# A change to a kernel

A Trainium2 kernel in raw Bass for eight cores. Each change is traced through the code before it is run; then its result is given, and at the end why.

## The inputs

From the reference program:

~~~python
D_MODEL = 1024
BATCH = 1
SEQ = 512
DEPTH = 1
N_ATTN_HEADS = 8
HEAD_DIM = 64
ATTN_WIDTH = N_ATTN_HEADS * HEAD_DIM
MOBA_BLOCK = 256
MOBA_TOPK = 3
MOBA_Q_BLOCK = 64
N_SGU_GROUPS = 8
SGU_GROUP_DIM = 64
SGU_WIDTH = N_SGU_GROUPS * SGU_GROUP_DIM
SGU_CHUNK = 128
D_FF = 2816
CONV_WIDTH = 3
N_MOD = 6
EPS = 1e-6
IN_WIDTH = 3 * ATTN_WIDTH + 2 * SGU_WIDTH + 2 * D_MODEL
kernel_name = 'hybrid_moba_gmlp_convffn_adaln'
_drawn_inputs = setup_inputs
def setup_inputs(seed: int = 0) -> dict:
    key = jax.random.key(seed)
    ks = jax.random.split(key, 18)
    def nrm(k, shape, scale):
        return jax.random.normal(k, shape, jnp.float32) * scale
    L = DEPTH
    return {
        'x': nrm(ks[0], (BATCH, SEQ, D_MODEL), 1.0),
        'c': nrm(ks[1], (BATCH, D_MODEL), 1.0),
        'w_mod': nrm(ks[2], (L, D_MODEL, N_MOD * D_MODEL), 0.5 * D_MODEL ** -0.5),
        'b_mod': nrm(ks[3], (L, N_MOD * D_MODEL), 0.02),
        'g_mix': 1.0 + nrm(ks[4], (L, D_MODEL), 0.05),
        'w_in': nrm(ks[5], (L, D_MODEL, IN_WIDTH), D_MODEL ** -0.5),
        'g_sgu': 1.0 + nrm(ks[6], (L, SGU_WIDTH), 0.05),
        'w_sgu_s': nrm(ks[7], (L, N_SGU_GROUPS, SGU_CHUNK, SGU_CHUNK), SGU_CHUNK ** -0.5),
        'b_sgu_s': 1.0 + nrm(ks[8], (L, N_SGU_GROUPS, SGU_CHUNK), 0.1),
        'w_attn_br': nrm(ks[9], (L, ATTN_WIDTH, D_MODEL), ATTN_WIDTH ** -0.5),
        'w_sgu_br': nrm(ks[10], (L, SGU_WIDTH, D_MODEL), SGU_WIDTH ** -0.5),
        'w_out': nrm(ks[11], (L, D_MODEL, D_MODEL), D_MODEL ** -0.5),
        'g_ffn': 1.0 + nrm(ks[12], (L, D_MODEL), 0.05),
        'w_up': nrm(ks[13], (L, D_MODEL, 2 * D_FF), D_MODEL ** -0.5),
        'w_conv': nrm(ks[14], (L, CONV_WIDTH, 2 * D_FF), CONV_WIDTH ** -0.5),
        'b_conv': nrm(ks[15], (L, 2 * D_FF), 0.02),
        'w_down': nrm(ks[16], (L, D_FF, D_MODEL), D_FF ** -0.5),
        'g_final': 1.0 + nrm(ks[17], (D_MODEL,), 0.05),
    }
def setup_inputs(seed=0):
    import zlib
    import numpy as np
    out = dict(_drawn_inputs(seed))
    spreads = {}
    factors = {'b_mod': 2.904,
     'g_mix': 6.102,
     'g_sgu': 8.0,
     'b_sgu_s': 5.113,
     'g_ffn': 4.069,
     'b_conv': 8.0}
    for name, (base, spread) in spreads.items():
        noise = np.random.default_rng([zlib.crc32(name.encode()), seed]).standard_normal(out[name].shape)
        drawn = base * np.exp(spread * noise) if base else spread * noise
        out[name] = jnp.asarray(drawn.astype(out[name].dtype))
    for name, factor in factors.items():
        out[name] = (out[name] * factor).astype(out[name].dtype)
    return out
~~~

## The kernel

This version passes the check below. Parts that the changes do not touch are left out, as marked.

~~~python
from contextlib import ExitStack
import concourse.bass as bass
from concourse import mybir
P = 128
CORES = 8
D_MODEL, SEQ, HEADS, HEAD_DIM = 1024, 512, 8, 64
WIDTH = HEADS * HEAD_DIM
GROUPS, CHUNK = 8, 128
D_FF = 2816
EPS = 1e-6
KC = D_MODEL // P
WC = WIDTH // P
FC = D_FF // P
TT = SEQ // P
OWN = SEQ // CORES
HALO = 2
ROWS = OWN + HALO
WINDOW = CHUNK + OWN
FIRST = WINDOW - ROWS
LATER = WINDOW - P
N = 512
MASKED = -3.0e38
TILE = 2 * N
BLOCKS = TILE // P
T_KV = 0
T_Q = T_KV + KC
T_VS = T_Q + WC
T_U = T_VS + KC // 2
T_GATES = T_U + WC
T_BRANCH = T_GATES + 2 * KC
T_OUT = T_BRANCH + 2 * KC // 2
T_UP = T_OUT + KC
UP_GROUPS = FC // 2
BEHIND = 2
UP_AT = [T_UP + 4 * g + 2 * max(0, g - BEHIND) for g in range(UP_GROUPS)]
DOWN_AT = [UP_AT[g + BEHIND] + 4 if g + BEHIND < UP_GROUPS else UP_AT[-1] + 6 + 2 * (g + BEHIND - UP_GROUPS)
           for g in range(UP_GROUPS)]
TILES = T_UP + 3 * FC
PAIR = 2
SLOTS = 16
UNDER_WAY = 5
SHIFT_M, SCALE_M, GATE_M, SHIFT_F, SCALE_F, GATE_F = (KC * n for n in range(6))
MODS = [at + k for k in range(KC) for at in (SCALE_M, SHIFT_M)]
MODS += [at + k for at in (GATE_M, SCALE_F, SHIFT_F, GATE_F) for k in range(KC)]
STREAM = []
late = iter(range(2 * KC, 6 * KC))
def more(*what, mods=0):
    STREAM.extend([*what, *(("mod", next(late)) for _ in range(mods))])
for k in range(KC):
    more(("mod", 2 * k), ("mod", 2 * k + 1), ("tile", T_KV + k), mods=2 * (k >= 2))
for t in range(T_Q, T_GATES):
    more(("tile", t), mods=(t - T_Q) % 3 == 2)
for t in range(T_GATES, T_BRANCH):
    more(("tile", t), mods=(t - T_GATES) % 2)
more(*(("tile", t) for t in range(T_BRANCH, T_UP)))
for g in range(UP_GROUPS):
    more(*(("tile", t) for t in range(UP_AT[g], UP_AT[g] + 4)), mods=2 * (g < 4))
    if g >= BEHIND:
        more(("tile", DOWN_AT[g - BEHIND]), ("tile", DOWN_AT[g - BEHIND] + 1))
more(*(("tile", t) for t in range(DOWN_AT[-BEHIND], TILES)))
assert len(STREAM) == TILES + len(MODS) and len(MODS) == 6 * KC and len(STREAM) % PAIR == 0
PLACE = {what: n for n, what in enumerate(STREAM)}
UP_BANKS = (0, 1, 6, 7)
OUT_BANKS = (2, 3, 7)
DOWN_BANK, OWN_BANK, GATE_BANK, GAIN_BANK = 2, 3, 4, 5
LAST = 2
LAST_BANKS = (GATE_BANK, GAIN_BANK, 0)
PARTS = [slice(0, N // 2), slice(N // 2, 3 * N // 4), slice(3 * N // 4, N)]
HALVES = [slice(n * N // 2, (n + 1) * N // 2) for n in range(2)]
C_BMOD = 0
C_GMIX = C_BMOD + 6 * KC
C_GFFN = C_GMIX + KC
C_WCONV = C_GFFN + KC
C_BCONV = C_WCONV + 3 * 2 * FC
C_GSGU = C_BCONV + 2 * FC
C_GFINAL = C_GSGU + WC
C_KEEP = C_GFINAL + KC
C_ROW = C_KEEP + 1
N_COLS = C_ROW + 1
F32 = mybir.dt.float32
ALU = mybir.AluOpType
ACT = mybir.ActivationFunctionType
def decoder_slice(nc, xT, cols_in, c_in, stream, w_near, w_far, few_in, out):
    with ExitStack() as ctx:
        def sem(name):
            return ctx.enter_context(nc.semaphore(name))
        def sb(name, shape):
            return ctx.enter_context(nc.sbuf_tensor(name, shape, F32))
        ring = sb("ring", [P, SLOTS, PAIR * TILE])
        h = sb("h", [P, KC, SEQ])
        kT = sb("kT", [P, WC, SEQ])
        v = sb("v", [P, TT, WIDTH])
        vs = sb("vs", [P, 2, WIDTH])
        vs_squares = sb("vs_squares", [P, 2, WIDTH])
        spatial = sb("spatial", [P, 2, GROUPS + 1, ROWS])
        few = sb("few", [2, WC * ROWS + SEQ])
        half_of = sb("half_of", [2, P])
        bias = sb("bias", [P, WC, ROWS])
        mask = sb("mask", [ROWS, SEQ])
        c_act = sb("c_act", [P, D_MODEL])
        cols = sb("cols", [P, N_COLS])
        mod_sum = sb("mod_sum", [P, 6 * KC])
        mod = sb("mod", [P, 6 * KC])
        gain = sb("gain", [P, 2, KC])
        ident = sb("ident", [P, P])
        ones = sb("ones", [P, P])
        eps = sb("eps", [P, 1])
        small = sb("small", [P, 24])
        rstd = sb("rstd", [P, SEQ])
        own = sb("own", [P, KC, ROWS])
        own_squares = sb("own_squares", [P, KC, ROWS])
        own_rstd = sb("own_rstd", [P, 1, ROWS])
        qT = sb("qT", [P, WC, ROWS])
        u = sb("u", [P, WC, ROWS])
        mixed = sb("mixed", [P, WC, ROWS])
        gates = sb("gates", [P, 2 * KC, ROWS])
        probs = sb("probs", [ROWS, 2, SEQ])
        probsT = sb("probsT", [P, 2, TT, ROWS])
        attn = sb("attn", [P, WC, ROWS])
        merged = sb("merged", [P, KC, ROWS])
        h2 = sb("h2", [P, KC, ROWS])
        conv = sb("conv", [P, 3, 4, OWN])
        glu = sb("glu", [P, FC, OWN])
        pair = sb("pair", [P, P])
        bank = [ctx.enter_context(nc.psum_tensor(f"bank{n}", [P, N], F32)) for n in range(8)]
        def square(k):
            return (kT, v)[k // WC][:, k % WC]
        def turned(b):
            return bank[b][:, :WC * ROWS].rearrange("p (c r) -> p c r", r=ROWS)
        def out_bank(c):
            return bank[OUT_BANKS[c % 3]][:, :ROWS]
        diagonal = kT.rearrange("p c (n q) -> p (c n) q", q=P)
        own_tok, gate_tok, gain_tok, final = (v[:, n] for n in range(4))
        scaled = kT[:, 0]
        cols_landed = sem("cols_landed")
        c_landed = sem("c_landed")
        x_landed = [sem(f"x_landed{n}") for n in range(4)]
        sgu_landed = sem("sgu_landed")
        few_landed = sem("few_landed")
        few_spread = sem("few_spread")
        mask_built = sem("mask_built")
        bias_saved = sem("bias_saved")
        half_built = sem("half_built")
        landed = [sem(f"landed{n}") for n in range(SLOTS)]
        last_landed = [sem(f"last_landed{n}") for n in range(1 + len(PARTS))]
        out_landed = sem("out_landed")
        consts_built = sem("consts_built")
        dve_order = sem("dve_order")
        tile_done = sem("tile_done")
        mod_used = sem("mod_used")
        c_spread = sem("c_spread")
        c_ready = sem("c_ready")
        own_saved = sem("own_saved")
        squared = sem("squared")
        summed_four = sem("summed_four")
        squares_summed = sem("squares_summed")
        root_ready = sem("root_ready")
        normed = sem("normed")
        mod_ready = sem("mod_ready")
        h_ready = sem("h_ready")
        kv_done = sem("kv_done")
        k_ready = sem("k_ready")
        v_ready = sem("v_ready")
        qT_ready = sem("qT_ready")
        vs_ready = sem("vs_ready")
        vs_mean_ready = sem("vs_mean_ready")
        vs_root_ready = sem("vs_root_ready")
        vs_normed = sem("vs_normed")
        spatial_masked = sem("spatial_masked")
        u_ready = sem("u_ready")
        spatial_done = sem("spatial_done")
        gated = sem("gated")
        scores_done = sem("scores_done")
# ... lines 174 to 189 left out
        conv_begun = sem("conv_begun")
        conv_done = sem("conv_done")
        silu_done = sem("silu_done")
        glu_ready = sem("glu_ready")
        down_in = sem("down_in")
        pair_built = sem("pair_built")
        diagonal_ready = sem("diagonal_ready")
        spread_done = sem("spread_done")
        spread_saved = sem("spread_saved")
        summed_but_last = sem("summed_but_last")
        last_done = sem("last_done")
        rstd_ready = sem("rstd_ready")
        out_ready = [sem(f"out_ready{n}") for n in range(2)]
        def wait_landed(engine, what):
            entry = PLACE[what] // PAIR
            engine.wait_ge(landed[entry % SLOTS], 16 * (entry // SLOTS + 1))
        def wait_tiles(engine, t):
            engine.wait_ge(tile_done, t)
        def lies_at(what):
            place = PLACE[what]
            return ring[:, place // PAIR % SLOTS, place % PAIR * TILE:(place % PAIR + 1) * TILE]
        def tile_at(t):
            return lies_at(("tile", t))
        block = ctx.enter_context(nc.Block())
        @block.sync
        def _(sp):
            def load_x(n):
                chunks = slice(n * KC // 4, (n + 1) * KC // 4)
                sp.dma_start(h[:, chunks], xT[n]).then_inc(x_landed[n], 16)
            def load(entry):
                if entry >= SLOTS:
                    for of, m in STREAM[(entry - SLOTS) * PAIR:(entry - SLOTS + 1) * PAIR]:
                        sp.wait_ge(mod_used if of == "mod" else tile_done, m + 1)
                if entry >= UNDER_WAY:
                    sp.wait_ge(landed[(entry - UNDER_WAY) % SLOTS], 16 * ((entry - UNDER_WAY) // SLOTS + 1))
                slot = entry % SLOTS
                if entry < len(STREAM) // PAIR - 1:
                    sp.dma_start(ring[:, slot], stream[:, entry]).then_inc(landed[slot], 16)
                else:
                    for n, part in enumerate((slice(0, TILE), *(slice(TILE + 2 * p.start, TILE + 2 * p.stop) for p in PARTS))):
                        sp.dma_start(ring[:, slot, part], stream[:, entry, part]).then_inc(last_landed[n], 16)
            sp.dma_start(c_act[:1], c_in).then_inc(c_landed, 16)
            for n in range(4):
                load_x(n)
            sp.dma_start(cols[:], cols_in).then_inc(cols_landed, 16)
            for entry in range(len(STREAM) // PAIR):
                if entry == PLACE["tile", T_Q] // PAIR:
                    sp.dma_start(spatial[:, 0], w_near).then_inc(sgu_landed, 16)
                    sp.dma_start(spatial[:LATER, 1], w_far).then_inc(sgu_landed, 16)
                    sp.dma_start(few[:], few_in).then_inc(few_landed, 16)
                load(entry)
            for n in range(2):
                sp.wait_ge(out_ready[n], 1)
                sp.dma_start(out[:, HALVES[n]], final[:, HALVES[n]]).then_inc(out_landed, 16)
            sp.wait_ge(out_landed, 32)
        @block.gpsimd
        def _(pool):
            pool.memset(eps[:], EPS).then_inc(consts_built, 1)
            pool.memset(ones[:], 1.0).then_inc(consts_built, 1)
            pool.wait_ge(consts_built, 2)
            pool.affine_select(out=ident[:], in_=ones[:], compare_op=ALU.is_equal, fill=0.0, base=0,
                               pattern=[[-1, P]], channel_multiplier=1).then_inc(consts_built, 1)
            for n in range(4):
                pool.wait_ge(x_landed[n], 16)
            pool.tensor_copy(own[:], h[:, :, FIRST:WINDOW]).then_inc(own_saved, 1)
            pool.wait_ge(consts_built, 3)
            for n, source in enumerate((ident, pair)):
                if n:
                    pool.wait_ge(pair_built, n)
                pool.affine_select(out=pair[:], in_=source[:], compare_op=ALU.not_equal, fill=1.0, base=OWN * (1 - 2 * n),
                                   pattern=[[-1, P]], channel_multiplier=1).then_inc(pair_built, 1)
            halves_at = dict(pattern=[[1, P]], fill=0.0, compare_op=ALU.is_ge)
            pool.affine_select(out=half_of[:], in_=ones[:2], base=0, channel_multiplier=-(P // 2), **halves_at).then_inc(half_built, 1)
            pool.wait_ge(half_built, 1)
            halves_at = dict(pattern=[[-1, P]], fill=0.0, compare_op=ALU.is_ge)
            pool.affine_select(out=half_of[:], in_=half_of[:], base=P // 2 - 1, channel_multiplier=P // 2, **halves_at) \
                .then_inc(half_built, 1)
            pool.wait_ge(cols_landed, 16)
            for of, (source, at) in enumerate(((cols, C_GFINAL), (mod, GATE_F))):
                pool.wait_ge(mod_ready, KC + 2 + of)
                for c in range(KC):
                    pool.tensor_scalar(diagonal[:, of * KC + c], ident[:], source[:, at + c:at + c + 1], None, ALU.mult) \
                        .then_inc(diagonal_ready, 1)
        @block.scalar
        def _(act):
            for k in range(0, KC, 2):
                act.wait_ge(x_landed[k // 2], 16)
                act.activation(square(k), h[:, k], ACT.Square).then_inc(squared, 1)
                if k >= WC:
                    n = (k - WC) // 2
                    act.wait_ge(c_spread, n + 1)
                    act.activation(c_act[:, n * N:(n + 1) * N], bank[1 + n][:], ACT.Silu).then_inc(c_ready, 1)
            act.wait_ge(squares_summed, 1)
            act.wait_ge(consts_built, 1)
            act.activation(rstd[:], bank[0][:], ACT.Sqrt, scale=1.0 / D_MODEL, bias=eps[:]).then_inc(root_ready, 1)
            for k in range(KC):
                act.wait_ge(normed, k + 1)
                act.wait_ge(mod_ready, k + 1)
                act.activation(h[:, k], h[:, k], ACT.Identity, scale=gain[:, 0, k:k + 1],
                               bias=mod[:, SHIFT_M + k:SHIFT_M + k + 1]).then_inc(h_ready, 1)
            for c in range(WC):
                act.wait_ge(kv_done, c + 1)
                act.copy(kT[:, c], bank[c][:]).then_inc(k_ready, 1)
            act.wait_ge(few_spread, 2)
            act.copy(bias[:], turned(1)).then_inc(bias_saved, 1)
            wait_tiles(act, T_VS)
            act.activation(qT[:], turned(2), ACT.Copy, scale=HEAD_DIM ** -0.5).then_inc(qT_ready, 1)
            wait_tiles(act, T_U)
            act.activation(vs[:, 0], bank[4][:], ACT.Gelu_apprx_tanh).then_inc(vs_ready, 1)
            act.activation(vs[:LATER, 1], bank[5][:LATER], ACT.Gelu_apprx_tanh).then_inc(vs_ready, 1)
            wait_tiles(act, T_GATES)
            act.activation(u[:], turned(6), ACT.Gelu_apprx_tanh).then_inc(u_ready, 1)
            act.wait_ge(vs_mean_ready, 1)
            act.activation(small[:, 4:6], small[:, 2:4], ACT.Sqrt).then_inc(vs_root_ready, 1)
            for i in range(1 + WC):
                if i:
                    for e in range(2):
                        act.wait_ge(probs_turned, 2 * (i - 1) + e + 1)
                        if i > 1:
                            act.wait_ge(heads_done, i - 1)
                        act.copy(probsT[:, e], turned(2 + e)).then_inc(probsT_ready, 1)
                    wait_tiles(act, T_GATES + WC * i)
                    act.activation(gates[:, (i - 1) * WC:i * WC], turned(4 + (i - 1) % 2), ACT.Tanh, scale=0.5) \
                        .then_inc(gate_ready, 1)
                if i < WC:
                    for e in range(2):
                        act.wait_ge(scores_masked, 2 * i + e + 1)
                        act.activation(probs[:, e], probs[:, e], ACT.Exp, scale=-1.0, bias=small[:ROWS, 8 + e:9 + e],
                                       accum_out=small[:ROWS, 10 + e:11 + e]).then_inc(exp_done, 1)
            act.wait_ge(heads_done, WC)
            act.copy(attn[:], turned(7)).then_inc(attn_ready, 1)
            def load_root():
                act.activation(small[:1, 19:20], eps[:1], ACT.Sqrt)
            load_root()
            for c in range(KC):
                act.wait_ge(mixed_in, c + 1)
                act.activation(own_squares[:, c], own[:, c], ACT.Square).then_inc(own_squared, 1)
            act.wait_ge(own_summed, 1)
            act.activation(own_rstd[:, 0], bank[5][:, :ROWS], ACT.Sqrt, scale=1.0 / D_MODEL, bias=eps[:]) \
                .then_inc(own_root_ready, 1)
            act.wait_ge(own_scaled, 2)
            act.wait_ge(mod_ready, KC + 2)
            for k in range(WC, KC):
                act.activation(h2[:, k], h2[:, k], ACT.Identity, scale=gain[:, 1, k:k + 1],
                               bias=mod[:, SHIFT_F + k:SHIFT_F + k + 1]).then_inc(h2_begun, 1)
            def begin_conv(g):
                wait_tiles(act, UP_AT[g] + 4)
                if g >= 3:
                    act.wait_ge(glu_ready, g - 2)
                for j in range(4):
                    at = 2 * g + j % 2 + j // 2 * FC
                    act.activation(conv[:, g % 3, j], turned(UP_BANKS[g % 4])[:, j, HALO:], ACT.Identity,
                                   scale=cols[:, C_WCONV + 2 * 2 * FC + at:C_WCONV + 2 * 2 * FC + at + 1],
                                   bias=cols[:, C_BCONV + at:C_BCONV + at + 1]).then_inc(conv_begun, 1)
            def silu(g):
                act.wait_ge(conv_done, g + 1)
                act.activation(conv[:, g % 3, :2], conv[:, g % 3, :2], ACT.Silu).then_inc(silu_done, 1)
            for g in range(UP_GROUPS + 1):
                if g < UP_GROUPS - 1:
# ... lines 349 to 353 left out
                for at, spread, to, b in ((5, KC, own_tok, OWN_BANK), (6, KC, gain_tok, GAIN_BANK), (9, 2 * KC, gate_tok, GATE_BANK)):
                    if g == at:
                        act.wait_ge(spread_done, spread)
                        act.copy(to, bank[b][:]).then_inc(spread_saved, 1)
            load_root()
            for n, part in enumerate(PARTS):
                act.wait_ge(down_in, n + 1)
                act.activation(vs_squares[:, 0, part], final[:, part], ACT.Square, accum_out=small[:, 12 + n:13 + n]) \
                    .then_inc(own_squared, 1)
            act.wait_ge(own_summed, 2)
            act.activation(small[:, 16:17], bank[OWN_BANK][:, :1], ACT.Sqrt, scale=1.0 / D_MODEL, bias=eps[:]) \
                .then_inc(own_root_ready, 1)
            act.wait_ge(rstd_ready, 1)
            act.activation(final[:, HALVES[1]], scaled[:, HALVES[1]], ACT.Copy, scale=small[:, 15:16]).then_inc(out_ready[1], 1)
        @block.vector
        def _(dve):
            order = [0]
            def then(ins):
                order[0] += 1
                ins.then_inc(dve_order, 1)
                dve.wait_ge(dve_order, order[0])
            summed = [0]
            def sum_mods(count):
                for i in range(summed[0], summed[0] + count):
                    wait_landed(dve, ("mod", i))
                    w = lies_at(("mod", i))
                    dve.tensor_tensor_reduce(w, w, c_act[:], 1.0, 0.0, ALU.mult, ALU.add, mod_sum[:, MODS[i]:MODS[i] + 1]) \
                        .then_inc(mod_used, 1)
                summed[0] += count
            def add_bias(at, width):
                dve.wait_ge(mod_used, summed[0])
                return dve.tensor_tensor(mod[:, at:at + width], mod_sum[:, at:at + width],
                                         cols[:, C_BMOD + at:C_BMOD + at + width], ALU.add)
            def find_gain(n, at, g_at, k, width):
                return dve.scalar_tensor_tensor(out=gain[:, n, k:k + width], in0=mod[:, at + k:at + k + width], scalar=1.0,
                                                in1=cols[:, g_at + k:g_at + k + width], op0=ALU.add, op1=ALU.mult)
            def early_mod(k):
                sum_mods(2)
                add_bias(SHIFT_M + k, 1)
                then(add_bias(SCALE_M + k, 1))
                find_gain(0, SCALE_M, C_GMIX, k, 1).then_inc(mod_ready, 1)
            for pair in range(KC // 2):
                k = 2 * pair
                dve.wait_ge(x_landed[pair], 16)
                then(dve.tensor_tensor(square(k + 1), h[:, k + 1], h[:, k + 1], ALU.mult))
                dve.wait_ge(squared, pair + 1)
                ins = dve.tensor_tensor(square(k), square(k), square(k + 1), ALU.add)
                if pair % 2:
                    then(ins)
                    dve.tensor_tensor(square(k - 2), square(k - 2), square(k), ALU.add).then_inc(summed_four, 1)
            dve.wait_ge(c_ready, 2)
            dve.wait_ge(cols_landed, 16)
            early_mod(0)
            dve.wait_ge(root_ready, 1)
            then(dve.reciprocal(rstd[:], rstd[:]))
            dve.wait_ge(own_saved, 1)
            for k in range(KC):
                dve.tensor_tensor(h[:, k], h[:, k], rstd[:], ALU.mult).then_inc(normed, 1)
                if k + 1 < KC:
                    early_mod(k + 1)
            sum_mods(12)
            for n in range(TT):
                if n < TT - 1:
                    dve.wait_ge(kv_done, WC + n + 1)
                else:
                    wait_tiles(dve, T_Q)
                dve.tensor_copy(v[:, n], bank[4 + n][:]).then_inc(v_ready, 1)
            sum_mods(4)
            dve.wait_ge(few_spread, 1)
            dve.tensor_scalar(mask[:], bank[0][:ROWS], cols[:ROWS, C_ROW:C_ROW + 1], MASKED, ALU.is_gt, ALU.mult) \
                .then_inc(mask_built, 1)
            dve.wait_ge(sgu_landed, 16 * 2)
            for n, rows in enumerate((P, LATER)):
                weights, counts = spatial[:rows, n, :GROUPS], spatial[:rows, n, GROUPS:]
                dve.tensor_tensor(weights, weights, counts.broadcast_to([rows, GROUPS, ROWS]), ALU.mult).then_inc(spatial_masked, 1)
            dve.wait_ge(mask_built, 1)
            def find_vs_mean():
                then(dve.memset(small[:, 0:2], 1.0))
                for n, rows in enumerate((P, LATER)):
                    dve.wait_ge(vs_ready, n + 1)
                    then(dve.tensor_tensor_reduce(vs_squares[:rows, n], vs[:rows, n], vs[:rows, n], 1.0, 0.0,
                                                  ALU.mult, ALU.add, small[:rows, n:n + 1]))
                dve.tensor_scalar(small[:, 2:4], small[:, 0:2], 1.0 / WIDTH, EPS, ALU.mult, ALU.add) \
                    .then_inc(vs_mean_ready, 1)
            def norm_vs():
                dve.wait_ge(vs_root_ready, 1)
                then(dve.reciprocal(small[:, 6:8], small[:, 4:6]))
                for n, rows in enumerate((P, LATER)):
                    dve.tensor_scalar(vs[:rows, n], vs[:rows, n], small[:rows, 6 + n:7 + n], None, ALU.mult) \
                        .then_inc(vs_normed, 1)
            def mask_scores(i):
                for e in range(2):
                    n = 2 * i + e
                    dve.wait_ge(scores_done, n + 1)
                    if i:
                        dve.wait_ge(probs_turned, n - 1)
                    dve.tensor_tensor_reduce(probs[:, e], bank[e][:ROWS], mask[:], -1.0, -MASKED, ALU.add, ALU.min,
                                             small[:ROWS, 8 + e:9 + e]).then_inc(scores_masked, 1)
            def norm_probs(i):
                for e in range(2):
                    dve.wait_ge(exp_done, 2 * i + e + 1)
                    then(dve.reciprocal(small[:ROWS, 20 + e:21 + e], small[:ROWS, 10 + e:11 + e]))
                    dve.tensor_scalar(probs[:, e], probs[:, e], small[:ROWS, 20 + e:21 + e], None, ALU.mult) \
                        .then_inc(probs_ready, 1)
            find_vs_mean()
            norm_vs()
            for i in range(WC):
                mask_scores(i)
                norm_probs(i)
                sum_mods(2)
                if i == 1:
                    dve.wait_ge(spatial_done, 1)
# ... lines 466 to 470 left out
                    then(ins)
                    dve.tensor_tensor(u[:], u[:], mixed[:], ALU.mult).then_inc(gated, 1)
            add_bias(SHIFT_F, KC).then_inc(mod_ready, 1)
            add_bias(GATE_M, KC)
# ... lines 475 to 483 left out
            for n in range(2):
                half = slice(n * WC, (n + 1) * WC)
                wait_tiles(dve, T_BRANCH + KC // 2 + 2 * (n + 1))
                then(dve.scalar_tensor_tensor(out=gates[:, half], in0=gates[:, half], scalar=1.0, in1=turned((4, 6)[n]),
                                              op0=ALU.add, op1=ALU.mult))
                dve.tensor_tensor(merged[:, half], merged[:, half], gates[:, half], ALU.add).then_inc(merged_ready, 1)
            for c in range(KC):
                wait_tiles(dve, T_OUT + c + 1)
                dve.scalar_tensor_tensor(out=own[:, c], in0=out_bank(c), scalar=mod[:, GATE_M + c:GATE_M + c + 1], in1=own[:, c],
                                         op0=ALU.mult, op1=ALU.add).then_inc(mixed_in, 1)
            dve.wait_ge(own_root_ready, 1)
            then(dve.reciprocal(own_rstd[:], own_rstd[:]))
# ... lines 496 to 510 left out
            def add_taps(g):
                for tap in (1, 0):
                    if tap:
                        dve.wait_ge(conv_begun, 4 * (g + 1))
                    for j in range(4):
                        at = C_WCONV + tap * 2 * FC + 2 * g + j % 2 + j // 2 * FC
                        ins = dve.scalar_tensor_tensor(out=conv[:, g % 3, j], in0=turned(UP_BANKS[g % 4])[:, j, tap:tap + OWN],
                                                       scalar=cols[:, at:at + 1], in1=conv[:, g % 3, j],
                                                       op0=ALU.mult, op1=ALU.add)
                        if tap and j == 3:
                            then(ins)
                ins.then_inc(conv_done, 1)
            def gate_glu(g):
                dve.wait_ge(silu_done, g + 1)
                dve.tensor_tensor(glu[:, 2 * g:2 * g + 2], conv[:, g % 3, :2], conv[:, g % 3, 2:], ALU.mult) \
                    .then_inc(glu_ready, 1)
            for g in range(UP_GROUPS + 1):
# ... lines 528 to 533 left out
                if g < 4:
                    sum_mods(2)
                    if g == 3:
                        add_bias(GATE_F, KC).then_inc(mod_ready, 1)
            wait_tiles(dve, DOWN_AT[-LAST])
            dve.wait_ge(spread_saved, 3)
            then(dve.tensor_tensor(final, bank[DOWN_BANK][:], gate_tok, ALU.mult))
            dve.tensor_tensor(own_tok, own_tok, final, ALU.add).then_inc(summed_but_last, 1)
            dve.wait_ge(summed_but_last, 1)
            for n, part in enumerate(PARTS):
                dve.wait_ge(last_done, n + 1)
                then(dve.tensor_tensor(final[:, part], bank[LAST_BANKS[n]][:, :part.stop - part.start], gate_tok[:, part], ALU.mult))
                dve.tensor_tensor(final[:, part], final[:, part], own_tok[:, part], ALU.add).then_inc(down_in, 1)
            for n, part in enumerate(PARTS):
                dve.wait_ge(down_in, n + 1)
                ins = dve.tensor_tensor(scaled[:, part], final[:, part], gain_tok[:, part], ALU.mult)
            then(ins)
            dve.wait_ge(own_root_ready, 2)
            dve.reciprocal(small[:, 15:16], small[:, 16:17]).then_inc(rstd_ready, 1)
            dve.wait_ge(rstd_ready, 1)
            dve.tensor_scalar(final[:, HALVES[0]], scaled[:, HALVES[0]], small[:, 15:16], None, ALU.mult).then_inc(out_ready[0], 1)
        @block.tensor
        def _(pe):
            def halves(to, w, moving, first, last):
                for e in range(2):
                    at = slice(P // 2 * e, P // 2 * (e + 1))
                    ins = pe.matmul(to[at], w[:, at], moving, start=first, stop=last)
                return ins
            def dense(to, t, first, blocks, moving):
                for b in range(blocks):
                    at = slice((first + b) * P, (first + b + 1) * P)
                    ins = halves(to, tile_at(t)[:, at], moving(b), b == 0, b == blocks - 1)
                return ins
            def own_h(k):
                return h[:, k, FIRST:WINDOW]
            def of(source):
                return lambda k: source[:, k]
            def turn(source, in_bank):
                for c in range(WC):
                    ins = pe.transpose(turned(in_bank)[:, c], source[:, c * P:(c + 1) * P], ident[:ROWS, :ROWS])
                return ins
            pe.wait_ge(consts_built, 2)
            pe.wait_ge(c_landed, 16)
            for n in range(2):
                pe.matmul(bank[1 + n][:], ones[:1], c_act[:1, n * N:(n + 1) * N], start=True, stop=True).then_inc(c_spread, 1)
            for n in range(2):
                pe.wait_ge(summed_four, n + 1)
                ins = pe.matmul(bank[0][:], ones[:], square(4 * n), start=n == 0, stop=n == 1)
            ins.then_inc(squares_summed, 1)
            pe.wait_ge(c_ready, 2)
            pe.wait_ge(root_ready, 1)
            for k in range(KC):
                t = T_KV + k
                pe.wait_ge(h_ready, k + 1)
                wait_landed(pe, ("tile", t))
                w = tile_at(t)
                for c in range(WC):
                    ins = pe.matmul(bank[c][:], w[:, c * P:(c + 1) * P], h[:, k], start=k == 0, stop=k == KC - 1)
                    if k == KC - 1:
                        ins.then_inc(kv_done, 1)
                for n in range(TT):
                    ins = pe.matmul(bank[4 + n][:], h[:, k, n * P:(n + 1) * P], w[:, N:], start=k == 0, stop=k == KC - 1)
                    if k == KC - 1 and n < TT - 1:
                        ins.then_inc(kv_done, 1)
                ins.then_inc(tile_done, 1)
            pe.wait_ge(few_landed, 16)
            pe.wait_ge(k_ready, 2)
            pe.wait_ge(half_built, 2)
            pe.matmul(bank[0][:ROWS], ones[:1, :ROWS], few[:1, WC * ROWS:], start=True, stop=True).then_inc(few_spread, 1)
            pe.matmul(bank[1][:, :WC * ROWS], half_of[:], few[:, :WC * ROWS], start=True, stop=True).then_inc(few_spread, 1)
            pe.wait_ge(k_ready, 3)
            for c in range(WC):
# ... lines 606 to 608 left out
            for j in range(KC // 2):
                wait_landed(pe, ("tile", T_VS + j))
                for half in range(2):
                    k, w = 2 * j + half, tile_at(T_VS + j)[:, half * N:(half + 1) * N]
                    pe.matmul(bank[4][:], h[:, k, :P], w, start=k == 0, stop=k == KC - 1)
                    ins = pe.matmul(bank[5][:LATER], h[:, k, P:WINDOW], w, start=k == 0, stop=k == KC - 1)
                ins.then_inc(tile_done, 1)
            def score(p):
                for e in range(2):
                    rows = slice(64 * e, 64 * e + 64)
                    if p:
                        pe.wait_ge(scores_masked, 2 * p - 1 + e)
                    pe.matmul(bank[e][:ROWS], qT[rows, p], kT[rows, p], start=True, stop=True).then_inc(scores_done, 1)
            def turn_probs(p):
                for e in range(2):
                    n = 2 * p + e
                    pe.wait_ge(probs_ready, n + 1)
                    if p:
                        pe.wait_ge(probsT_ready, n - 1)
                    turn(probs[:, e], 2 + e).then_inc(probs_turned, 1)
            def weigh_values(p):
                pe.wait_ge(probsT_ready, 2 * p + 2)
                for e in range(2):
                    head = slice((2 * p + e) * HEAD_DIM, (2 * p + e + 1) * HEAD_DIM)
                    for n in range(TT):
                        ins = pe.matmul(turned(7)[64 * e:64 * e + 64, p], v[:, n, head], probsT[:, e, n],
                                        start=n == 0, stop=n == TT - 1)
                ins.then_inc(heads_done, 1)
            def mix_tokens():
                pe.wait_ge(vs_normed, 2)
                pe.wait_ge(spatial_masked, 2)
                pe.wait_ge(u_ready, 1)
                for g in range(GROUPS):
                    at = slice(g * HEAD_DIM, (g + 1) * HEAD_DIM)
                    to = turned(6)[64 * (g % 2):64 * (g % 2) + 64, g // 2]
                    pe.matmul(to, vs[:, 0, at], spatial[:, 0, g], start=True, stop=False)
                    ins = pe.matmul(to, vs[:LATER, 1, at], spatial[:LATER, 1, g], start=False, stop=True)
                ins.then_inc(spatial_done, 1)
# ... lines 647 to 650 left out
            score(0)
            pe.wait_ge(v_ready, TT)
            for c in range(WC):
                wait_landed(pe, ("tile", T_U + c))
                dense(turned(6)[:, c], T_U + c, 0, BLOCKS, own_h).then_inc(tile_done, 1)
            pe.wait_ge(vs_ready, 2)
            pe.wait_ge(consts_built, 3)
            for i in range(WC):
                if i:
# ... lines 660 to 672 left out
            def branch(t, to, source):
                wait_landed(pe, ("tile", t))
                dense(to[:, t % 2 * 2], t, 0, WC, of(source))
                dense(to[:, t % 2 * 2 + 1], t, WC, WC, of(source)).then_inc(tile_done, 1)
# ... lines 677 to 688 left out
            def merged_part(k):
                pe.wait_ge(merged_ready, k // WC + 1)
                return merged[:, k]
            for c in range(KC):
                if c >= 3:
                    pe.wait_ge(mixed_in, c - 2)
                wait_landed(pe, ("tile", T_OUT + c))
                dense(out_bank(c), T_OUT + c, 0, BLOCKS, of(merged) if c else merged_part).then_inc(tile_done, 1)
            for c in range(KC):
                pe.wait_ge(own_squared, c + 1)
                ins = pe.matmul(bank[5][:, :ROWS], ones[:], own_squares[:, c], start=c == 0, stop=c == KC - 1)
            ins.then_inc(own_summed, 1)
            def h2_part(k):
                pe.wait_ge(h2_ready, k // WC + 1)
                return h2[:, k]
            def by_tokens(b, c):
                return bank[b][c // WC * OWN:(c // WC + 1) * OWN, c % WC * P:(c % WC + 1) * P]
            def spread_own_and_gain(c):
                pe.wait_ge(diagonal_ready, c + 1)
                pe.matmul(by_tokens(OWN_BANK, c), own[:, c, HALO:], ident[:], start=True, stop=True)
                pe.matmul(by_tokens(GAIN_BANK, c), ones[:, :OWN], diagonal[:, c], start=True, stop=True).then_inc(spread_done, 1)
            def spread_gate(c):
                pe.wait_ge(diagonal_ready, KC + c + 1)
                pe.matmul(by_tokens(GATE_BANK, c), ones[:, :OWN], diagonal[:, KC + c], start=True, stop=True).then_inc(spread_done, 1)
            def down(g):
                pe.wait_ge(glu_ready, g + 1)
                for n in range(2):
                    f, t = 2 * g + n, DOWN_AT[g] + n
                    wait_landed(pe, ("tile", t))
                    for e in range(2):
                        ins = pe.matmul(bank[DOWN_BANK][OWN * e:OWN * (e + 1)], glu[:, f], tile_at(t)[:, e * N:(e + 1) * N],
                                        start=f == 0, stop=f == FC - 2 * LAST - 1)
                    ins.then_inc(tile_done, 1)
            pe.wait_ge(mixed_in, KC)
            pe.wait_ge(own_root_ready, 1)
            for g in range(UP_GROUPS):
                if g >= 4:
                    pe.wait_ge(conv_done, g - 3)
                for j in range(4):
                    t = UP_AT[g] + j
                    wait_landed(pe, ("tile", t))
                    dense(turned(UP_BANKS[g % 4])[:, j], t, 0, BLOCKS, h2_part if t == T_UP else of(h2)).then_inc(tile_done, 1)
                if g >= BEHIND:
                    down(g - BEHIND)
# ... lines 733 to 764 left out
def kernel(**inputs):
# ... lines 766 to 768 left out
    def a(name):
        return np.asarray(inputs[name])
    def columns(rows):
        return rows.reshape(-1, P).T
    def by_rows(w):
        k, n = w.shape
        return w.reshape(k // (2 * P), 2, P, n // N, N).transpose(3, 0, 2, 1, 4).reshape(-1, P, TILE)
    def by_outputs(w):
        k, n = w.shape
        blocks = w.reshape(k // P, P, n // P, P).transpose(2, 0, 1, 3).reshape(-1, BLOCKS, P, P)
        return blocks.transpose(0, 2, 1, 3).reshape(-1, P, TILE)
# ... lines 780 to 795 left out
        "stream": np.stack([w_modT[MODS[n]] if kind == "mod" else tiles[n] for kind, n in STREAM])
# ... lines 797 to 801 left out
    for core in range(CORES):
# ... lines 803 to 820 left out
    aps = [nc.dram_tensor(name, maps[0][name].shape, mybir.dt.from_np(maps[0][name].dtype), kind="ExternalInput").ap()
           for name in names]
    out = nc.dram_tensor("out", (P, N), F32, kind="ExternalOutput").ap()
# ... lines 824 to 827 left out
~~~

## The check

Each version is built for the chip and then run in the instruction-level simulator with its race detector on. The run must end, and the outputs must be finite and agree with the reference within bounds. A version can fail by a data race, a semaphore race, a deadlock, NaN or inf, wrong values, a read of memory that it has not written, or a refusal by the build. The simulator fills memory that was never written with NaN and refuses most reads of bytes that still belong to an earlier tile.

## Change 1, to the kernel above

~~~diff
--- before.py
+++ after.py
@@ -62,6 +62,7 @@
 PLACE = {what: n for n, what in enumerate(STREAM)}
 UP_BANKS = (0, 1, 6, 7)
 OUT_BANKS = (2, 3, 7)
+SUM_BANKS, RSTD_BANK = (0, 3, 4, 5), 7
 DOWN_BANK, OWN_BANK, GATE_BANK, GAIN_BANK = 2, 3, 4, 5
 LAST = 2
 LAST_BANKS = (GATE_BANK, GAIN_BANK, 0)
@@ -125,6 +126,9 @@
         bank = [ctx.enter_context(nc.psum_tensor(f"bank{n}", [P, N], F32)) for n in range(8)]
         def square(k):
             return (kT, v)[k // WC][:, k % WC]
+        diagonals = vs_squares[:, 0]
+        def rstd_by_tokens(n):
+            return diagonals[:, n * P:(n + 1) * P]
         def turned(b):
             return bank[b][:, :WC * ROWS].rearrange("p (c r) -> p c r", r=ROWS)
         def out_bank(c):
@@ -142,6 +146,7 @@
         bias_saved = sem("bias_saved")
         half_built = sem("half_built")
         landed = [sem(f"landed{n}") for n in range(SLOTS)]
+        second_landed = sem("second_landed")
         last_landed = [sem(f"last_landed{n}") for n in range(1 + len(PARTS))]
         out_landed = sem("out_landed")
         consts_built = sem("consts_built")
@@ -152,9 +157,13 @@
         c_ready = sem("c_ready")
         own_saved = sem("own_saved")
         squared = sem("squared")
-        summed_four = sem("summed_four")
+        squared_too = sem("squared_too")
         squares_summed = sem("squares_summed")
         root_ready = sem("root_ready")
+        rstd_found = sem("rstd_found")
+        rstd_diagonal = [sem(f"rstd_diagonal{n}") for n in range(2)]
+        rstd_spread = sem("rstd_spread")
+        rstd_saved = sem("rstd_saved")
         normed = sem("normed")
         mod_ready = sem("mod_ready")
         h_ready = sem("h_ready")
@@ -202,6 +211,8 @@
         out_ready = [sem(f"out_ready{n}") for n in range(2)]
         def wait_landed(engine, what):
             entry = PLACE[what] // PAIR
+            if PLACE[what] == 1:
+                engine.wait_ge(second_landed, 16)
             engine.wait_ge(landed[entry % SLOTS], 16 * (entry // SLOTS + 1))
         def wait_tiles(engine, t):
             engine.wait_ge(tile_done, t)
@@ -223,7 +234,10 @@
                 if entry >= UNDER_WAY:
                     sp.wait_ge(landed[(entry - UNDER_WAY) % SLOTS], 16 * ((entry - UNDER_WAY) // SLOTS + 1))
                 slot = entry % SLOTS
-                if entry < len(STREAM) // PAIR - 1:
+                if not entry:
+                    sp.dma_start(ring[:, slot, :TILE], stream[:, entry, :TILE]).then_inc(landed[slot], 16)
+                    sp.dma_start(ring[:, slot, TILE:], stream[:, entry, TILE:]).then_inc(second_landed, 16)
+                elif entry < len(STREAM) // PAIR - 1:
                     sp.dma_start(ring[:, slot], stream[:, entry]).then_inc(landed[slot], 16)
                 else:
                     for n, part in enumerate((slice(0, TILE), *(slice(TILE + 2 * p.start, TILE + 2 * p.stop) for p in PARTS))):
@@ -272,16 +286,26 @@
                         .then_inc(diagonal_ready, 1)
         @block.scalar
         def _(act):
+            def load_root():
+                act.activation(small[:1, 19:20], eps[:1], ACT.Sqrt)
+            act.wait_ge(consts_built, 1)
             for k in range(0, KC, 2):
                 act.wait_ge(x_landed[k // 2], 16)
                 act.activation(square(k), h[:, k], ACT.Square).then_inc(squared, 1)
-                if k >= WC:
-                    n = (k - WC) // 2
-                    act.wait_ge(c_spread, n + 1)
-                    act.activation(c_act[:, n * N:(n + 1) * N], bank[1 + n][:], ACT.Silu).then_inc(c_ready, 1)
-            act.wait_ge(squares_summed, 1)
-            act.wait_ge(consts_built, 1)
-            act.activation(rstd[:], bank[0][:], ACT.Sqrt, scale=1.0 / D_MODEL, bias=eps[:]).then_inc(root_ready, 1)
+                if not k:
+                    for n in range(2):
+                        act.wait_ge(c_spread, n + 1)
+                        act.activation(c_act[:, n * N:(n + 1) * N], bank[1 + n][:], ACT.Silu).then_inc(c_ready, 1)
+                if k == 2:
+                    load_root()
+            for n in range(TT):
+                act.wait_ge(squares_summed, n + 1)
+                act.activation(small[:, n:n + 1], bank[SUM_BANKS[n]][:, :1], ACT.Sqrt, scale=1.0 / D_MODEL, bias=eps[:]).then_inc(root_ready, 1)
+            act.wait_ge(rstd_found, 1)
+            for n in (0, 1):
+                act.activation(rstd_by_tokens(n), ident[:], ACT.Copy, scale=small[:, TT + n:TT + n + 1]).then_inc(rstd_diagonal[0], 1)
+            act.wait_ge(rstd_spread, 2)
+            act.copy(rstd[:], bank[RSTD_BANK][:]).then_inc(rstd_saved, 1)
             for k in range(KC):
                 act.wait_ge(normed, k + 1)
                 act.wait_ge(mod_ready, k + 1)
@@ -318,8 +342,6 @@
                                        accum_out=small[:ROWS, 10 + e:11 + e]).then_inc(exp_done, 1)
             act.wait_ge(heads_done, WC)
             act.copy(attn[:], turned(7)).then_inc(attn_ready, 1)
-            def load_root():
-                act.activation(small[:1, 19:20], eps[:1], ACT.Sqrt)
             load_root()
             for c in range(KC):
                 act.wait_ge(mixed_in, c + 1)
@@ -388,29 +410,31 @@
                 return dve.scalar_tensor_tensor(out=gain[:, n, k:k + width], in0=mod[:, at + k:at + k + width], scalar=1.0,
                                                 in1=cols[:, g_at + k:g_at + k + width], op0=ALU.add, op1=ALU.mult)
             def early_mod(k):
-                sum_mods(2)
+                sum_mods(2 * (k + 1) - summed[0])
                 add_bias(SHIFT_M + k, 1)
                 then(add_bias(SCALE_M + k, 1))
                 find_gain(0, SCALE_M, C_GMIX, k, 1).then_inc(mod_ready, 1)
             for pair in range(KC // 2):
                 k = 2 * pair
                 dve.wait_ge(x_landed[pair], 16)
-                then(dve.tensor_tensor(square(k + 1), h[:, k + 1], h[:, k + 1], ALU.mult))
-                dve.wait_ge(squared, pair + 1)
-                ins = dve.tensor_tensor(square(k), square(k), square(k + 1), ALU.add)
-                if pair % 2:
-                    then(ins)
-                    dve.tensor_tensor(square(k - 2), square(k - 2), square(k), ALU.add).then_inc(summed_four, 1)
+                dve.tensor_tensor(square(k + 1), h[:, k + 1], h[:, k + 1], ALU.mult).then_inc(squared_too, 1)
+            dve.wait_ge(consts_built, 3)
+            dve.wait_ge(root_ready, TT)
+            dve.reciprocal(small[:, TT:2 * TT], small[:, :TT]).then_inc(rstd_found, 1)
+            dve.wait_ge(rstd_found, 1)
+            for n in (2, 3):
+                dve.tensor_scalar(rstd_by_tokens(n), ident[:], small[:, TT + n:TT + n + 1], None, ALU.mult).then_inc(rstd_diagonal[1], 1)
             dve.wait_ge(c_ready, 2)
             dve.wait_ge(cols_landed, 16)
+            sum_mods(1)
+            dve.wait_ge(own_saved, 1)
+            dve.wait_ge(rstd_spread, 2)
+            dve.tensor_tensor(h[:, 0], h[:, 0], bank[RSTD_BANK][:], ALU.mult).then_inc(normed, 1)
             early_mod(0)
-            dve.wait_ge(root_ready, 1)
-            then(dve.reciprocal(rstd[:], rstd[:]))
-            dve.wait_ge(own_saved, 1)
-            for k in range(KC):
+            dve.wait_ge(rstd_saved, 1)
+            for k in range(1, KC):
+                early_mod(k)
                 dve.tensor_tensor(h[:, k], h[:, k], rstd[:], ALU.mult).then_inc(normed, 1)
-                if k + 1 < KC:
-                    early_mod(k + 1)
             sum_mods(12)
             for n in range(TT):
                 if n < TT - 1:
@@ -576,12 +600,17 @@
             pe.wait_ge(c_landed, 16)
             for n in range(2):
                 pe.matmul(bank[1 + n][:], ones[:1], c_act[:1, n * N:(n + 1) * N], start=True, stop=True).then_inc(c_spread, 1)
+            for k in range(KC):
+                pe.wait_ge(squared_too if k % 2 else squared, k // 2 + 1)
+                for n in range(TT):
+                    ins = halves(bank[SUM_BANKS[n]][:, :1], square(k)[:, n * P:(n + 1) * P], ones[:, :1], k == 0, k == KC - 1)
+                    if k == KC - 1:
+                        ins.then_inc(squares_summed, 1)
             for n in range(2):
-                pe.wait_ge(summed_four, n + 1)
-                ins = pe.matmul(bank[0][:], ones[:], square(4 * n), start=n == 0, stop=n == 1)
-            ins.then_inc(squares_summed, 1)
+                pe.wait_ge(rstd_diagonal[n], 2)
+                pe.matmul(bank[RSTD_BANK][:, n * N // 2:(n + 1) * N // 2], ones[:], diagonals[:, n * N // 2:(n + 1) * N // 2],
+                          start=True, stop=True).then_inc(rstd_spread, 1)
             pe.wait_ge(c_ready, 2)
-            pe.wait_ge(root_ready, 1)
             for k in range(KC):
                 t = T_KV + k
                 pe.wait_ge(h_ready, k + 1)
~~~

### Trace

1. Hunks in order.
   - Constants: `SUM_BANKS = (0, 3, 4, 5)`, `RSTD_BANK = 7`.
   - Buffers: `diagonals` aliases `vs_squares[:, 0]`, 512 columns.
   - Semaphores: `second_landed`, `squared_too`, `rstd_found`, two `rstd_diagonal`, `rstd_spread` and `rstd_saved` are new; `summed_four` goes.
   - `wait_landed`: place 1 also waits on `second_landed`. `load`: entry 0 becomes two DMAs.
   - Scalar: Silu moves to k = 0 and `load_root` to k = 2. Four roots go to `small[:, 0:4]`, then two diagonals and a copy of bank 7 to `rstd`.
   - Vector: squares without adds, reciprocal to `small[:, 4:8]`, two diagonals, `h[:, 0]` scaled straight from bank 7, `early_mod` reordered.
   - Tensor: one-column sums into four banks, then two spreading matmuls into bank 7.

2. Entry 0. `ring[:, 0, :TILE]` increments `landed[0]` to 16; the other half increments `second_landed` to 16. Mod 0 has place 0 and waits on the first. Mod 1 has place 1 and waits on both. Could entry 16 overwrite the second half before it lands? It waits for `mod_used` of 2, and that increment follows the vector engine's wait on `second_landed`. Each semaphore has one DMA in flight, so the 16s are not mixed.

3. Stream progress. Places for k = 0, 1 take three each and for k = 2..7 five each, 36 in all, entries 0..17. Mods 14 and 15 lie at places 31 and 32, entries 15 and 16. Entry 16 needs mods 0 and 1 used; entry 17 needs tile 0 and mod 2. `sum_mods(1)` gives summed = 1; `early_mod(0)` adds 2·1−1 = 1; each later k adds 2, ending at 16 before `sum_mods(12)`, the old count. For k = 1..7, `early_mod(k)` ahead of the normalization of k waits on no later PE tile, so no cycle appears.

4. Scalar start. Does Silu at k = 0 wait on something behind itself? It needs `c_spread`, which PE issues after `consts_built` 2 and `c_landed`, before any square. No cycle. Silu for n = 0 writes `c_act[:, 0:512]` while PE may read `c_act[:1, 512:1024]`: disjoint. Banks 1 and 2 are read while PE writes 0, 3, 4, 5. The early `load_root` reads `eps`, covered by `consts_built` 1, and its definition now precedes both calls.

5. Squares. Scalar makes k = 0, 2, 4, 6, vector 1, 3, 5, 7. PE at k = 0 waits `squared` 1, at k = 1 `squared_too` 1, at k = 3 `squared_too` 2, at k = 7 `squared_too` 4. The removed adds took with them the cross-engine read that `squared` guarded; PE now carries that wait itself.

6. Sums. `halves` writes partitions 0..63 and 64..127 of column 0, stationary 128×64, moving `ones[:, :1]`. Output partition is the token of block n. Does one half's start erase the other's partial sum? By the Trainium skill's PSUM page the clear covers the bank on the quadrants written; the halves use quadrants 0–1 and 2–3. One group per bank and half, starting at k = 0 only. `squares_summed` rises 1..4 on the second half, and matmuls complete in order. Scalar reads bank 0 after 1 while PE works on 3, 4, 5.

7. `small`. Roots fill 0..3; the vector waits `root_ready` 4, writes 4..7, and waits `rstd_found` before reading its own pointers 6 and 7. Scalar reads 4 and 5 after `rstd_found`. `ident` was built at `consts_built` 3, which the vector waits on before that increment, so the scalar read inherits it. Later the memset of 0..1 and the writes of 2..7 follow `rstd_spread` 2, hence both engines' diagonal reads.

8. Diagonals and spreading. Blocks 0, 1 come from scalar under `rstd_diagonal[0]`, blocks 2, 3 from vector under `rstd_diagonal[1]`; each reaches 2. The matmuls take columns 0..255 and 256..511, all bytes written. The column sum with `ones` repeats each token's reciprocal on 128 partitions. The second start clears bits of bank 7, not the first half's finished data. Reuse of `vs_squares` by `find_vs_mean` comes after `rstd_spread` 2.

9. Removed `pe.wait_ge(root_ready, 1)`. PE overwrites banks 0..7 in the K/V loop. Roots precede the scalar diagonals in scalar order, and `rstd_diagonal[0]` 2 covers banks 0, 3, 4, 5. `c_ready` 2 covers 1 and 2. For bank 7, `h_ready` 1 follows the scalar copy and, through `normed` 1, the vector read. PE is ordered against every reader.

10. Readers of bank 7 against each other. Scalar: `act.wait_ge(rstd_spread, 2)` then `act.copy(rstd[:], bank[RSTD_BANK][:])`. Vector: `dve.wait_ge(rstd_spread, 2)` then `dve.tensor_tensor(h[:, 0], h[:, 0], bank[RSTD_BANK][:], ALU.mult)`. Is one ordered before the other? The copy's `rstd_saved` is waited on only after `early_mod(0)`, behind the vector read. The scalar waits `normed` 1 only after its copy. The same increment releases both, each reads 512 columns on 128 partitions, and no printed line separates them.

11. Does that matter when both only read? The Trainium skill's PSUM page says two engines on one bank and quadrant collide, scalar read with vector read included, with error 1004 and mostly wrong data. Could the vector be delayed past the copy? It must first finish `sum_mods(1)`, which depends on entry 0's landing, and `own_saved`. Nothing forces either to be late. Whether the simulator's detector counts a read pair is not settled by the printed lines.

12. Remaining items. `h[:, 0]` is overwritten after `own_saved` and after both square readers, through `root_ready`. The vector op has a single PSUM input. `h[:, 1]` onward use `rstd` after `rstd_saved` 1. `ACT.Copy` with a pointer scale is also used for `final`. About six more semaphores is small growth.

13. Weighing. Arithmetic, ring, counts and SBUF reuse close. The one open place is the pair of unordered full-bank reads of bank 7, released by the same semaphore value. The forecast is a PSUM bank conflict between scalar and vector, reported as a race. If the detector ignores read pairs, the change should pass.

Verdict before the run: it fails with a data race (chance of passing: 47 in 100).

### Result

The version failed with a data race.

~~~text
PsumBankConflict: PSUM bank conflict (core 0): Activation READ(bank7) and the earlier DVE READ(bank7) both use PSUM bank 7, partitions 0-31, and nothing orders them: the earlier instruction is DVE instruction #10 and engine Activation is only synchronized with DVE instructions through #7.
Prior Instruction I-675 : DVE TensorTensor wait:S[rstd_spread]>=2 out=[dt.float32@h_set:[[4096, 128], [1, 512]]] in=[dt.float32@h_set:[[4096, 128], [1, 512]], dt.float32@bank7_set:[[512, 128], [1, 512]]] op=AluOpType.mult  update:S[normed]++1
Current Instruction I-434 : ACT TensorCopy wait:S[rstd_spread]>=2 out=[dt.float32@rstd_set:[[512, 128], [1, 512]]] in=[dt.float32@bank7_set:[[512, 128], [1, 512]]]  update:S[rstd_saved]++1
~~~

## Trying a fix

Step 10 found this pair: DVE #10 (I-675) and the `rstd` copy (I-434) read bank 7, both released by `rstd_spread` 2; Activation knows DVE only through #7. A repair can order them; waiting for `normed` 1 before the copy keeps the direct scaling of `h[:, 0]`.

~~~diff
--- before.py
+++ after.py
@@ -306,4 +306,5 @@
                 act.activation(rstd_by_tokens(n), ident[:], ACT.Copy, scale=small[:, TT + n:TT + n + 1]).then_inc(rstd_diagonal[0], 1)
             act.wait_ge(rstd_spread, 2)
+            act.wait_ge(normed, 1)
             act.copy(rstd[:], bank[RSTD_BANK][:]).then_inc(rstd_saved, 1)
             for k in range(KC):
~~~

The first `normed` increment comes from the vector read of bank 7, so the copy now follows it. A cycle would need that read to wait for the copy, but `rstd_saved` is awaited only after `early_mod(0)`. The tensor engine still follows both readers through `h_ready` 1. No buffer or semaphore is added. What remains is a second fault hidden behind the first, which the traced counts make unlikely. Chance of passing: 88 in 100.

The patched version passed the check.

The patch cures the fault. The check found no second fault behind it; the patched version was not run on a chip. The change stays whole. Given up is the overlap of the two bank 7 reads: the copy also sits behind `sum_mods(1)` and `own_saved`. The order could be mended on the other side, by a wait for `rstd_saved` before the vector multiply, which would put the scaling of `h[:, 0]` behind the copy.

## Why change 1 failed

The deciding rule is in the Trainium skill's PSUM page: two engines may not use one bank and quadrant at once, two reads included. Before change 1 only the scalar engine read the sums in bank 0, and the vector took `rstd` from SBUF after `root_ready`. By the page's measurements, overlapping reads on a chip raise error 1004 and mostly return wrong data. Whether these two reads would overlap on a chip was not tested.

The trace in hindsight. The forecast was right, for the right cause. Step 10 decided it, and step 11 brought the rule that read pairs count.

Three details are false. Step 4 says the definition of `load_root` "now precedes both calls"; there are three calls, because the one at k = 2 is added to the two that stood before, and the definition precedes all three. Step 1 likewise describes as a move what is an added call. The third is in step 12: "after both square readers". `h[:, 0]` has one square reader, the scalar `ACT.Square` at k = 0; the vector squares only odd k. The conclusions of both steps stand.

The result settles the doubt in step 11, "Whether the simulator's detector counts a read pair": it does. The patched version keeps every line of the change, so its pass agrees with steps 2 to 9, `early_mod(k)` of step 3 and the vector's direct read of bank 7 in step 9 included. No run tested these parts one by one.

To carry over. When a change lets a second engine read a result straight from PSUM beside an existing evacuation copy, check that a wait orders the two reads wherever they touch the same bank and quadrant, even at different columns; a shared wait on the producer orders neither against the other. The same holds when one or both of the accesses write.
